# A change to a kernel

A Trainium2 kernel in Tile. Each change is traced through the code before it is run; then its result is given, and at the end why.

## The inputs

From the reference program:

~~~python
D_MODEL = 1024
BATCH = 1
SEQ = 256
DEPTH = 2
PL_DIM = 256
EPS = 1e-6
A_WIDTH = 512
A_GROUPS = 8
CONV_W = 3
SB_HEADS = 8
SB_HEAD_DIM = 64
SB_WIDTH = SB_HEADS * SB_HEAD_DIM
Q_BLOCK = 128
IN_EVEN = 3 * A_WIDTH + 3 * SB_WIDTH
MIX_EVEN = A_WIDTH + SB_WIDTH
C_WIDTH = 2048
C_GROUPS = 8
C_GROUP_DIM = C_WIDTH // C_GROUPS
CHUNK = 128
N_GROUPS = 4
EXP_PER_GROUP = 8
N_EXPERTS = N_GROUPS * EXP_PER_GROUP
TOP_K = 2
D_EXPERT = 256
N_EVEN = (DEPTH + 1) // 2
N_ODD = DEPTH // 2
kernel_name = "hybrid_conv_stickbreak_gmlp_hmoe"
_drawn_inputs = setup_inputs
def setup_inputs(seed: int = 0) -> dict:
    key = jax.random.key(seed)
    ks = jax.random.split(key, 24)
    D = D_MODEL
    return {
        "x": _nrm(ks[0], (BATCH, SEQ, D), 1.0),
        "p": _nrm(ks[1], (DEPTH, BATCH, SEQ, PL_DIM), 1.0),
        "norm_mix": _gain(ks[2], (DEPTH, D)),
        "norm_ffn": _gain(ks[3], (DEPTH, D)),
        "norm_pl": _gain(ks[4], (DEPTH, D)),
        "final_norm": _gain(ks[5], (D,)),
        "w_in_even": _nrm(ks[6], (N_EVEN, D, IN_EVEN), D ** -0.5),
        "conv_w_even": _nrm(ks[7], (N_EVEN, CONV_W, A_WIDTH), CONV_W ** -0.5),
        "w_out_even": _nrm(ks[8], (N_EVEN, MIX_EVEN, D), MIX_EVEN ** -0.5),
        "w_in_odd": _nrm(ks[9], (N_ODD, D, 2 * C_WIDTH), D ** -0.5),
        "g_v_odd": _gain(ks[10], (N_ODD, C_WIDTH)),
        "w_s_odd": _nrm(ks[11], (N_ODD, C_GROUPS, CHUNK, CHUNK), CHUNK ** -0.5),
        "b_s_odd": 1.0 + _nrm(ks[12], (N_ODD, C_GROUPS, CHUNK), 0.02),
        "w_out_odd": _nrm(ks[13], (N_ODD, C_WIDTH, D), C_WIDTH ** -0.5),
        "router_c": _nrm(ks[14], (DEPTH, D, N_GROUPS), D ** -0.5),
        "router_c_b": _nrm(ks[15], (DEPTH, N_GROUPS), 0.01),
        "router_f": _nrm(ks[16], (DEPTH, D, N_EXPERTS), D ** -0.5),
        "router_f_b": _nrm(ks[17], (DEPTH, N_EXPERTS), 0.01),
        "moe_w1": _nrm(ks[18], (DEPTH, N_EXPERTS, D, D_EXPERT), D ** -0.5),
        "moe_w3": _nrm(ks[19], (DEPTH, N_EXPERTS, D, D_EXPERT), D ** -0.5),
        "moe_w2": _nrm(ks[20], (DEPTH, N_EXPERTS, D_EXPERT, D), D_EXPERT ** -0.5),
        "w_pe": _nrm(ks[21], (DEPTH, PL_DIM, D), PL_DIM ** -0.5),
        "w_pg": _nrm(ks[22], (DEPTH, D, D), D ** -0.5),
    }
def setup_inputs(seed=0):
    import zlib
    import numpy as np
    out = dict(_drawn_inputs(seed))
    spreads = {}
    factors = {'norm_pl': 34.405,
     'final_norm': 7.271,
     'g_v_odd': 25.588,
     'b_s_odd': 17.959,
     'router_c_b': 24.66,
     'router_f_b': 3.669}
    for name, (base, spread) in spreads.items():
        noise = np.random.default_rng([zlib.crc32(name.encode()), seed]).standard_normal(out[name].shape)
        drawn = base * np.exp(spread * noise) if base else spread * noise
        out[name] = __import__('jax').numpy.asarray(drawn.astype(out[name].dtype))
    for name, factor in factors.items():
        out[name] = (out[name] * factor).astype(out[name].dtype)
    return out
~~~

## The kernel

This version passes the check below. Parts that the changes do not touch are left out, as marked.

~~~python
from contextlib import ExitStack
import concourse.bass as bass
import concourse.tile as tile
from concourse import mybir
from concourse.bass import ds
F32 = mybir.dt.float32
F32R = mybir.dt.float32r
BF16 = mybir.dt.bfloat16
I32 = mybir.dt.int32
AF = mybir.ActivationFunctionType
ALU = mybir.AluOpType
AX = mybir.AxisListType
P = 128
T = 256
D = 1024
KD = 8
EPS = 1e-6
NG = 4
EPG = 8
NE = 32
DE = 256
HEADS = 8
NEG = -1.0e30
BUFS = 14
SPARE = 4
UP_PIECES = 2
DOWN_PIECES = 2
MIX_PIECES = 1
AHEAD = 2
BIG_BUFS = 6
GROW_BUFS = 1
OVER_AT = 20
WARM = 26
EVEN_ENG = "aadada"
def body(tc, x, p, norm_mix, norm_ffn, norm_pl, final_norm,
         w_in_even, conv_w_even, w_out_even,
         w_in_odd, g_v_odd, w_s_odd, b_s_odd, w_out_odd,
         router_c, router_c_b, router_f, router_f_b,
         moe_w1, moe_w3, moe_w2, w_pe, w_pg, out, stop=None):
    nc = tc.nc
    ctx = ExitStack()
    ctx.enter_context(tc.manual_schedule())
    cp = ctx.enter_context(tc.tile_pool(name="cp", bufs=1))
    rawp = ctx.enter_context(tc.tile_pool(name="rawp", bufs=BUFS))
    bigp = ctx.enter_context(tc.tile_pool(name="bigp", bufs=BIG_BUFS))
    ap_ = ctx.enter_context(tc.tile_pool(name="actp", bufs=2))
    sp_ = ctx.enter_context(tc.tile_pool(name="smallp", bufs=2))
    pp = ctx.enter_context(tc.tile_pool(name="pp", bufs=2, space=bass.MemoryType.PSUM))
    def f(a):
        return a.bitcast(F32)
    def psum(name, tag="mm", dt=F32):
        n = 1024 if tag == "y" else 512
        return pp.tile([P, n], dt, name=name, tag=tag)
    def big(name, shape, dt=F32):
        return bigp.tile(shape, dt, name=name, tag="big")
    act_tag = {"att": "wa", "u": "wa", "sl": "wa", "ptok": "wa",
               "gt": "wb", "he": "wb",
               "hs": "wc", "yH": "wc", "gHL": "wc", "gTo": "wc",
               "rbc": "S", "rows": "ST", "grows": "ST", "jp": "S",
               "zc": "wd", "yL": "wd", "vsq": "wd", "Sov": "wd"}
    def act(name, shape, dt=F32):
        return ap_.tile(shape, dt, name=name, tag=act_tag.get(name, name),
                        bufs=1 if name == "junk" else 2)
    pairs = ("gts", "ss", "rstd", "msq")
    def small(name, shape, dt=F32):
        return sp_.tile(shape, dt, name=name, tag=name, bufs=2 if name in pairs else 1)
    loads, units = [], []
    pos = {"load": 0, "split": 0, "take": 0, "hold": 0}
    raws = {}
    done = {}
    def add_unit(srcs, eng="a", pieces=None):
        loads.append(srcs)
        width = sum(src.shape[1] * src.shape[2] for src, _ in srcs)
        units.append((width, eng, pieces or max(MIX_PIECES, len(srcs))))
    def emit_loads():
        while (pos["load"] < len(loads)
               and len(raws) + 2 * len(done) + 1 + SPARE + pos["hold"] <= BUFS):
            i = pos["load"]
            raw = rawp.tile([P, 2048], F32, name="raw", tag="raw")
            for src, o in loads[i]:
                a, b = src.shape[1], src.shape[2]
                nc.sync.dma_start(raw[:, o:o + a * b].rearrange("p (a b) -> p a b", b=b), src)
            raws[i] = raw
            pos["load"] += 1
    def split_pieces(i, apart=False):
        width, eng, pieces = units[i]
        wh = rawp.tile([P, 2048], F32R, name="wh", tag="raw")
        wl = rawp.tile([P, 2048], F32R, name="wl", tag="raw")
        raw = raws.pop(i)
        done[i] = (wh, wl)
        def hi(j):
            c = slice(j * width // pieces, (j + 1) * width // pieces)
            if eng == "a":
                nc.scalar.copy(wh[:, c], raw[:, c])
            else:
                nc.vector.tensor_copy(wh[:, c], raw[:, c])
        def lo(j):
            c = slice(j * width // pieces, (j + 1) * width // pieces)
            nc.vector.tensor_tensor(wl[:, c], raw[:, c], f(wh[:, c]), op=ALU.subtract)
        def piece(j):
            hi(j)
            lo(j)
        if apart:
            return [(lambda j=j: hi(j), lambda j=j: lo(j)) for j in range(pieces)]
        return [lambda j=j: piece(j) for j in range(pieces)]
    def ahead(n=None, between=None):
        while pos["split"] < min(pos["take"] + (AHEAD if n is None else n), len(units)):
            for i, pc in enumerate(split_pieces(pos["split"])):
                pc()
                if i == 0 and between is not None:
                    between()
                    between = None
            pos["split"] += 1
            emit_loads()
        if between is not None:
            between()
    def take(b, defer=False, keep=False):
        i = pos["take"]
        ahead(1 if defer else AHEAD + 1)
        pos["take"] += 1
        if not keep:
            for j in [j for j in done if j < i]:
                done.pop(j)
            emit_loads()
        return [w[:, 0:units[i][0]].rearrange("p (a b) -> p a b", b=b) for w in done[i]]
    def col_chunk(w, c0, parts=1, **kw):
        v = w[:, c0:c0 + 256].rearrange("(k p) n -> p k n", p=P)
        n = KD // parts
        add_unit([(v[:, i * n:(i + 1) * n, :], i * n * 256) for i in range(parts)],
                 **kw)
    def row_chunks(w, c0, eng="aa"):
        v = w[:, c0:c0 + 512].rearrange("(k p) n -> p k n", p=P)
        for k0 in (0, 4):
            add_unit([(v[:, k0:k0 + 4, :], 0)], eng[k0 // 4])
    def out_chunk(w, kt, **kw):
        add_unit([(w.rearrange("(k p) n -> p k n", p=P)[:, kt:kt + 2, :], 0)], **kw)
    def pe_chunk(li, n):
        add_unit([(w_pe[li].rearrange("(p j) n -> p j n", j=2)[:, :, n * 512:(n + 1) * 512], 0)])
    def moe_units(li):
        for e in range(NE + 1):
            if e < NE:
                for k0 in (0, 4):
                    add_unit([(w[li, e].rearrange("(p k) n -> p k n", k=KD)[:, k0:k0 + 4, :], o)
                              for w, o in ((moe_w1, 0), (moe_w3, 1024))], pieces=UP_PIECES)
            if e == NE:
                pe_chunk(li, 1)
            if e > 0:
                add_unit([(moe_w2[li, e - 1].rearrange("(p j) n -> p j n", j=2), 0)],
                         pieces=DOWN_PIECES)
# ... lines 150 to 154 left out
    for i in range(2):
        for j, c0 in enumerate((0, 1024, 512)):
            col_chunk(wi, c0 + 256 * i, eng=EVEN_ENG[3 * i + j])
    EVEN_ORDER = [4, 0, 6, 2]
    for i, kt in enumerate(EVEN_ORDER):
        out_chunk(wo, kt)
    pe_chunk(0, 0)
    def layer_units(li):
        moe_units(li)
        for c0 in (0, 512):
            row_chunks(w_pg[li], c0, "da" if c0 == 0 else "aa")
    layer_units(0)
    for b in range(4):
# ... lines 168 to 170 left out
    for i in range(8):
        out_chunk(w_out_odd[0], 2 * i)
        if i < 6:
            col_chunk(w_in_odd[0], 256 * (i + 2))
    pe_chunk(1, 0)
    layer_units(1)
    def mm3(ps, xs, ws, start, stop):
        n = len(xs)
        seq = ([(x[0], w[0]) for x, w in zip(xs, ws)] + [(x[1], w[0]) for x, w in zip(xs, ws)]
               + [(x[0], w[1]) for x, w in zip(xs, ws)])
        for i, (x, w) in enumerate(seq):
            nc.tensor.matmul(ps, x, w, start=start and i == 0, stop=stop and i == 3 * n - 1)
    h = cp.tile([P, 2, D], F32, name="h")
    def gain(row):
        g = cp.tile([P, D], F32, name="grow", tag="grow", bufs=GROW_BUFS)
        nc.gpsimd.dma_start(g, row.to_broadcast([P, D]))
        return g
    grows = act("grows", [8, P])
    rows = act("rows", [28, P])
    nc.sync.dma_start(h[:, 0], x[0, 0:P, :])
    nc.scalar.dma_start(grows, norm_mix[0].rearrange("(j c) -> j c", c=P))
    nc.sync.dma_start(h[:, 1], x[0, P:T, :])
    emit_loads()
    nc.scalar.dma_start(rows[0:12, :], conv_w_even[0].rearrange("i (j c) -> (i j) c", c=P))
    nc.scalar.dma_start(rows[12:28, :], g_v_odd[0].rearrange("(j c) -> j c", c=P))
    jp = act("jp", [P, P])
    nc.gpsimd.iota(jp, pattern=[[1, P]], base=0, channel_multiplier=-1,
                   allow_small_or_imprecise_dtypes=True)
    ident = cp.tile([P, P], F32, name="ident")
    nc.vector.tensor_scalar(ident, jp, 0.0, None, op0=ALU.is_equal)
    mhalf = cp.tile([P, 2], F32, name="mhalf")
    nc.vector.memset(mhalf, -0.5)
    ident_b = cp.tile([P, P], BF16, name="ident_b")
    nc.vector.tensor_copy(ident_b, ident)
    negmask = cp.tile([P, P], BF16, name="negmask")
    nc.vector.tensor_scalar(negmask, jp, 0.0, NEG, op0=ALU.is_le, op1=ALU.mult)
    negtri = cp.tile([P, P], F32, name="negtri")
    nc.vector.tensor_scalar(negtri, jp, 0.0, -1.0, op0=ALU.is_le, op1=ALU.mult)
    negones = cp.tile([P, P], F32, name="negones")
    nc.vector.memset(negones, -1.0)
    upper_b = cp.tile([P, P], BF16, name="upper_b")
    nc.vector.tensor_scalar(upper_b, jp, 0.0, None, op0=ALU.is_gt)
    ones_b = cp.tile([P, P], BF16, name="ones_b")
    nc.vector.memset(ones_b, 1.0)
    causal = cp.tile([P, P], F32, name="causal")
    nc.vector.tensor_scalar(causal, jp, 0.0, None, op0=ALU.is_ge)
    slots = cp.tile([P, P], F32, name="slots")
    nc.gpsimd.iota(slots, pattern=[[1, P]], base=0, channel_multiplier=0,
                   allow_small_or_imprecise_dtypes=True)
    desc = cp.tile([P, 2, 8], F32, name="desc")
    nc.gpsimd.iota(desc, pattern=[[0, 2], [-1, 8]], base=8, channel_multiplier=0,
                   allow_small_or_imprecise_dtypes=True)
    gbase = cp.tile([P, 2, NG], F32, name="gbase")
    nc.gpsimd.iota(gbase, pattern=[[0, 2], [256, NG]], base=0, channel_multiplier=0,
                   allow_small_or_imprecise_dtypes=True)
    gbase_b = cp.tile([P, 2, NG], BF16, name="gbase_b")
    nc.vector.tensor_copy(gbase_b, gbase)
    gcols = cp.tile([P, 8], F32, name="gcols")
    cols = cp.tile([P, 28], F32, name="cols")
    conv_c, gv_c = 0, 12
    def make_cols(dst, src, n, warm=0):
        tpc = psum("tpc", "tp")
        for _ in range(warm):
            nc.tensor.matmul(tpc[:, 128:256], ident_b, ident_b, start=True, stop=True)
        nc.tensor.transpose(tpc[:, 0:n], src, ident[0:n, 0:n])
        nc.vector.tensor_copy(dst, tpc[:, 0:n])
    def router_operands(li):
        wr = cp.tile([P, KD, 36], F32, name=f"wr{li}", tag="wr")
        nc.gpsimd.dma_start(wr[:, :, 0:NG], router_c[li].rearrange("(k p) n -> p k n", p=P))
        nc.gpsimd.dma_start(wr[:, :, NG:36], router_f[li].rearrange("(k p) n -> p k n", p=P))
        br = cp.tile([P, 36], F32, name=f"br{li}", tag="br", bufs=2)
        nc.gpsimd.dma_start(br[:, 0:NG], router_c_b[li:li + 1, :].to_broadcast([P, NG]))
        nc.gpsimd.dma_start(br[:, NG:36], router_f_b[li:li + 1, :].to_broadcast([P, NE]))
        return wr, br
    class Norm:
        def __init__(self, g, gained=True):
            self.ss = small("ss", [P, 2, 2])
            self.g = g
            self.hg = big("hg", [P, 2, D]) if gained else None
            self.r = None
        def gained(self, tt, n):
            c = slice(n * 512, (n + 1) * 512)
            nc.vector.tensor_tensor(self.hg[:, tt, c], h[:, tt, c], self.g[:, c], op=ALU.mult)
        def square(self, tt, n):
            c = slice(n * 512, (n + 1) * 512)
            junk = act("junk", [P, 512], BF16)
            nc.scalar.activation(junk, h[:, tt, c], AF.Square, scale=1.0 / 32.0,
                                 accum_out=self.ss[:, tt, n:n + 1])
        def quarter(self, tt, n):
            self.gained(tt, n)
            self.square(tt, n)
        def rstd(self, tts=(0, 1)):
            if self.r is None:
                self.r = small("rstd", [P, 2])
            s = slice(tts[0], tts[-1] + 1)
            rstd_of(self.r[:, s], self.ss[:, s, 0], self.ss[:, s, 1])
            return self.r
        def rows(self):
            ps = psum("rb", "tp")
            for tt in range(2):
                nc.tensor.transpose(ps[:, tt * P:(tt + 1) * P],
                                    self.r[:, tt:tt + 1].to_broadcast([P, P]), ident)
            rb = act("rbc", [P, T])
            nc.vector.tensor_copy(rb, ps[:, 0:T])
            return rb
    def rstd_of(r, a, b):
        e = small("msq", [P, 2])[:, 0:a.shape[1]]
        nc.vector.scalar_tensor_tensor(e, a, EPS, b, op0=ALU.add, op1=ALU.add)
        nc.gpsimd.tensor_tensor(r, e, mhalf[:, 0:a.shape[1]], op=ALU.pow)
    def turn(norm, tt, n, hi, lo):
        tp = psum("tp", "tp")
        for j in range(4):
            k = 4 * n + j
            nc.tensor.transpose(tp[:, j * P:(j + 1) * P], norm.hg[:, tt, k * P:(k + 1) * P], ident)
        tv = tp.rearrange("p (k t) -> p k t", t=P)
        dh = hi[:, 4 * n:4 * n + 4, tt * P:(tt + 1) * P]
        nc.scalar.copy(dh, tv)
        nc.vector.tensor_tensor(lo[:, 4 * n:4 * n + 4, tt * P:(tt + 1) * P], tv, f(dh),
                                op=ALU.subtract)
    def proj_cols(xH, xL, first=False):
        wh, wl = take(256)
        ps = psum("pc")
        seqs = []
        for c in range(2):
            s = slice(c * P, (c + 1) * P)
            o = ps[:, c * T:(c + 1) * T]
            seqs.append([[(o, w[:, k, s], xx[:, k, :]) for k in range(KD)]
                         for w, xx in ((wh, xH), (wh, xL), (wl, xH))])
        if first:
            seq = [m for i in range(3) for k in range(KD) for m in (seqs[0][i][k], seqs[1][i][k])]
        else:
            seq = [m for c in range(2) for i in range(3) for m in seqs[c][i]]
        for i, (o, w, xx) in enumerate(seq):
            st = i == 0 or (not first and i == 3 * KD)
            nc.tensor.matmul(o, w, xx, start=st, stop=True if first else i % (3 * KD) == 3 * KD - 1,
                             skip_group_check=first)
        return ps.rearrange("p (c t) -> p c t", t=T)
    def proj_rows(xH, xL, tag="mm", hook=None):
        pss = [psum("pr", tag)[:, 0:512] for _ in range(2)]
        for i in range(2):
            if i == 1 and hook is not None:
                hook()
            ahead()
            wh, wl = take(512, True)
            for tt in range(2):
                rows_part(pss[tt], xH, xL, wh, wl, i, tt, slice(0, 512))
        return pss
    def rows_part(ps, xH, xL, wh, wl, i, tt, c):
        s = slice(tt * P, (tt + 1) * P)
        mm3(ps, [(xH[:, 4 * i + k, s], xL[:, 4 * i + k, s]) for k in range(4)],
            [(wh[:, k, c], wl[:, k, c]) for k in range(4)], i == 0, i == 1)
    def out_acc(ps, ys, first, last, after=None, more=0):
        ahead(1 if last else AHEAD + 1 + more)
        wh, wl = take(D, True)
        for n in range(2):
            c = slice(n * 512, (n + 1) * 512)
            for tt in range(2):
                s = slice(tt * P, (tt + 1) * P)
                mm3(ps[tt][:, c], [(yH[:, s], yL[:, s]) for yH, yL in ys],
                    [(wh[:, j, c], wl[:, j, c]) for j in range(2)], first, last)
                if after is not None:
                    after(tt, n)
    def add_h(ps, tt, n):
        c = slice(n * 512, (n + 1) * 512)
        nc.vector.tensor_tensor(h[:, tt, c], h[:, tt, c], ps, op=ALU.add)
    def turn_plain(norm, tt, n, hT):
        tp = psum("tp", "tp")
        for j in range(4):
            k = 4 * n + j
            nc.tensor.transpose(tp[:, j * P:(j + 1) * P], norm.hg[:, tt, k * P:(k + 1) * P], ident)
        nc.scalar.copy(hT[:, 4 * n:4 * n + 4, tt * P:(tt + 1) * P],
                       tp.rearrange("p (k t) -> p k t", t=P))
    def finish_mixer(ops, ys, nxt, wr):
        hT = big("hT", [P, KD, T])
        lps = psum("lps", "mm")
        def logits(tt, n):
            for k in range(4 * n, 4 * n + 4):
                nc.tensor.matmul(lps[:, tt * 64:tt * 64 + 36], hT[:, k, tt * P:(tt + 1) * P],
                                 wr[:, k, :], start=(tt == 0 and k == 0), stop=True,
                                 skip_group_check=True)
        def after(tt, n):
            add_h(ops[tt][:, n * 512:(n + 1) * 512], tt, n)
            nxt.gained(tt, n)
            if n == 0 or tt == 0:
                nxt.square(tt, n)
            if (tt, n) == (0, 1):
                turn_plain(nxt, 0, 0, hT)
                turn_plain(nxt, 1, 0, hT)
        out_acc(ops, ys, False, True, after)
        turn_plain(nxt, 0, 1, hT)
        nxt.square(1, 1)
        nxt.rstd()
        logits(0, 0)
        logits(1, 0)
        (hi, lo), piece1 = split_pieces(pos["split"], apart=True)
        pos["split"] += 1
        hi()
        turn_plain(nxt, 1, 1, hT)
# ... lines 369 to 372 left out
    def bt(a):
        return a.unsqueeze(1).to_broadcast([P, 2, T])
    def even_mixer(norm, late_loads):
# ... lines 376 to 385 left out
        first = split_pieces(0, apart=True)
        pos["split"] = 1
        def view(a):
            return a.rearrange("p (a t) -> p a t", t=P)
# ... lines 390 to 394 left out
        first[0][0]()
        for k in range(KD):
            if k == 3:
                first[1][0]()
            nc.vector.scalar_tensor_tensor(view(xL[:, k, :]), xps[k // 2][:, k % 2],
                                           gcols[:, k:k + 1], view(f(xH[:, k, :])),
                                           op0=ALU.mult, op1=ALU.subtract)
        first[0][1]()
        first[1][1]()
        emit_loads()
        for n in range(2):
            norm.square(1, n)
        r = norm.rstd()
        late_loads()
        qk = big("qk", [P, 2, 4, T])
        ps = proj_cols(xH, xL, first=True)
        make_cols(cols, rows, 28)
        rb = norm.rows()
        nc.vector.scalar_tensor_tensor(qk[:, 0, 0:2, :], ps, 0.125, bt(rb), op0=ALU.mult,
                                       op1=ALU.mult)
        ps = proj_cols(xH, xL)
        nc.vector.scalar_tensor_tensor(qk[:, 0, 2:4, :], ps, 0.125, bt(rb), op0=ALU.mult,
                                       op1=ALU.mult)
        rb2 = act("rbc", [P, T])
        nc.vector.tensor_tensor(rb2, rb, rb, op=ALU.mult)
        for i in range(2):
            ps = proj_cols(xH, xL)
            nc.vector.tensor_tensor(qk[:, 1, 2 * i:2 * i + 2, :], ps, bt(rb), op=ALU.mult)
        vps = proj_rows(xH, xL)
        ahead()
        pT = turn_p(late["p"])
        v = big("v", [P, 2, 512])
        for tt in range(2):
            nc.scalar.activation(v[:, tt], vps[tt], AF.Copy, scale=r[:, tt:tt + 1])
        yH = big("yH", [P, 8, T], F32R)
        yL = big("yL", [P, 8, T], F32R)
        zs, sps, aTs = {}, {}, {}
        def att_z(hp):
            z = pp.tile([P, 2, 512], F32, name="z", tag="y")
            for i in range(2):
                rr = slice(i * 64, (i + 1) * 64)
                kT = qk[rr, 1, hp, :]
                qT = qk[rr, 0, hp, :]
                nc.tensor.matmul(z[:, i, 0:256], kT[:, 0:P], qT, start=True, stop=True)
                nc.tensor.matmul(z[:, i, 256:384], kT[:, P:T], qT[:, P:T], start=False, stop=True,
                                 skip_group_check=True)
                nc.tensor.matmul(z[:, i, 0:128], ident_b, negmask, start=False, stop=True,
                                 skip_group_check=True)
                nc.tensor.matmul(z[:, i, 256:384], ident_b, negmask, start=False, stop=True,
                                 skip_group_check=True)
            zs[hp] = z
        def att_soft(hps):
            for i, hp in enumerate(hps):
                zv = zs[hp][:, :, 0:384]
                sps[hp] = act("att", [P, 2, 384])
                if i == 0:
                    nc.scalar.activation(sps[hp], zv, AF.Abs)
                else:
                    nc.vector.tensor_scalar(sps[hp], zv, -1.0, None, op0=ALU.mult)
                    nc.vector.tensor_tensor(sps[hp], zv, sps[hp], op=ALU.max)
            for hp in hps:
                nc.scalar.activation(sps[hp], sps[hp], AF.Exp, scale=-1.0)
            for hp in hps:
                nc.scalar.activation(sps[hp], sps[hp], AF.Ln, bias=1.0)
            for hp in hps:
                nc.vector.scalar_tensor_tensor(sps[hp], zs[hp][:, :, 0:384], 0.0, sps[hp],
                                               op0=ALU.max, op1=ALU.add)
        def att_sum(hp):
            z, sp = zs[hp], sps[hp]
            for i in range(2):
                nc.tensor.matmul(z[:, i, 0:256], negtri, sp[:, i, 0:256], start=False, stop=True,
                                 skip_group_check=True)
                nc.tensor.matmul(z[:, i, 128:256], negones, sp[:, i, 256:384], start=False,
                                 stop=True, skip_group_check=True)
                nc.tensor.matmul(z[:, i, 256:384], negtri, sp[:, i, 256:384], start=False,
                                 stop=True, skip_group_check=True)
            nc.scalar.activation(sp, z[:, :, 0:384], AF.Exp)
            aTs[hp] = sp
        def att_av(hp):
            aT = aTs[hp]
            yb = psum("yb", "tp").rearrange("p (i t) -> p i t", t=T)
            for i in range(2):
                vs = slice(hp * P, (hp + 1) * P)
                nc.tensor.matmul(yb[:, i, :], v[:, 0, vs], aT[:, i, 0:256], start=True, stop=True)
                nc.tensor.matmul(yb[:, i, 128:256], v[:, 1, vs], aT[:, i, 256:384], start=False,
                                 stop=True, skip_group_check=True)
            for i in range(2):
                rr = slice(i * 64, (i + 1) * 64)
                nc.scalar.copy(yH[rr, 4 + hp, :], yb[rr, i, :])
                nc.vector.tensor_tensor(yL[rr, 4 + hp, :], yb[rr, i, :], f(yH[rr, 4 + hp, :]),
                                        op=ALU.subtract)
        def conv(gps, hs, i):
            zc = act("zc", [P, 2, T + 2])
            nc.vector.memset(zc[:, :, 0:2], 0.0)
            nc.vector.tensor_tensor(zc[:, :, 2:T + 2], gps, hs, op=ALU.mult)
            acc = act("hs", [P, 2, T])
            for c in range(2):
                j = 2 * i + c
                nc.vector.tensor_scalar(acc[:, c], zc[:, c, 0:T], cols[:, conv_c + j:conv_c + j + 1], None,
                                        op0=ALU.mult)
                for w in (1, 2):
                    nc.vector.scalar_tensor_tensor(acc[:, c], zc[:, c, w:T + w],
                                                   cols[:, conv_c + 4 * w + j:conv_c + 4 * w + j + 1],
                                                   acc[:, c],
                                                   op0=ALU.mult, op1=ALU.add)
            nc.vector.tensor_tensor(acc, acc, bt(rb), op=ALU.mult)
            return acc
        def conv_out(bps, acc, i):
            nc.vector.tensor_tensor(acc, bps, acc, op=ALU.mult)
            nc.scalar.copy(yH[:, 2 * i:2 * i + 2, :], acc)
            nc.vector.tensor_tensor(yL[:, 2 * i:2 * i + 2, :], acc, f(yH[:, 2 * i:2 * i + 2, :]),
                                    op=ALU.subtract)
        for i in range(2):
            pair = (2 * i, 2 * i + 1)
            for hp in pair:
                att_z(hp)
            att_soft(pair)
            hps = proj_cols(xH, xL)
            hs = act("hs", [P, 2, T])
            nc.vector.tensor_tensor(hs, hps, bt(rb2), op=ALU.mult)
            gps = proj_cols(xH, xL)
            for hp in pair:
                att_sum(hp)
            acc = conv(gps, hs, i)
            bps = proj_cols(xH, xL)
            for hp in pair:
                att_av(hp)
            conv_out(bps, acc, i)
        ops = [psum("ops", "y") for _ in range(2)]
        nxt = Norm(late["g"])
        for i, kt in enumerate(EVEN_ORDER):
            ys = [(yH[:, kt + j, :], yL[:, kt + j, :]) for j in range(2)]
            if i < 3:
                out_acc(ops, ys, i == 0, False, more=i == 2)
            if i == 3:
                lps, piece1 = finish_mixer(ops, ys, nxt, late["r"][0])
        return nxt, lps, piece1, pT
    def odd_mixer(norm, xH, xL, w_sT, b_bc, make_w_sT, g_next, ptok, wr, hook):
        rb = None
        v = [big("v0", [P, 4, 512]), big("v1", [P, 4, 512])]
        ssp = small("ssp", [P, 2, 4])
        for b in range(4):
            pss = proj_rows(xH, xL, ("mm", "y")[b % 2], hook=hook if b == 0 else None)
            if b == 0:
                r = norm.rstd()
            if b == 1:
                rb = norm.rows()
            if b == 2:
                make_w_sT()
                pT = turn_p(ptok)
            for tt in range(2):
                nc.scalar.activation(v[tt][:, b, :], pss[tt], AF.Gelu_apprx_tanh,
                                     scale=r[:, tt:tt + 1])
                sq = act("junk", [P, 512], BF16)
                nc.vector.scalar_tensor_tensor(sq, v[tt][:, b, :], 1.0 / 2048, v[tt][:, b, :],
                                               op0=ALU.mult, op1=ALU.mult,
                                               accum_out=ssp[:, tt, b:b + 1])
        def proj_u():
            ups = proj_cols(xH, xL)
            u = act("u", [P, 2, T])
            nc.vector.tensor_tensor(u, ups, bt(rb), op=ALU.mult)
            nc.scalar.activation(u, u, AF.Gelu_apprx_tanh)
            return u
        ss = small("ssv", [P, 2, 2])
        nc.vector.tensor_tensor(ss, ssp[:, :, 0:2], ssp[:, :, 2:4], op=ALU.add)
        rv = small("rv", [P, 2])
        rstd_of(rv, ss[:, :, 0], ss[:, :, 1])
# ... lines 562 to 564 left out
        def gate(i, u):
            gps = psum("gps", "tp").rearrange("p (j t) -> p j t", t=T)
            for j in range(2):
                dt = 2 * i + j
                for c in range(2):
                    vs = slice((dt % 4) * P, (dt % 4) * P + P)
                    nc.tensor.matmul(gps[:, j, c * P:(c + 1) * P], v[c][:, dt // 4, vs],
                                     wms[:, c, i, :], start=True, stop=True)
            gt = act("gt", [P, 2, T])
            for j in range(2):
                dt = 2 * i + j
                bb = b_bc[:, i, :].unsqueeze(1).to_broadcast([P, 2, P])
                nc.vector.scalar_tensor_tensor(
                    gt[:, j, :].rearrange("p (c t) -> p c t", t=P),
                    gps[:, j, :].rearrange("p (c t) -> p c t", t=P),
                    cols[:, gv_c + dt:gv_c + 1 + dt], bb, op0=ALU.mult, op1=ALU.add)
            nc.vector.tensor_tensor(gt, gt, u, op=ALU.mult)
            yH = act("yH", [P, 2, T], F32R)
            yL = act("yL", [P, 2, T], F32R)
            nc.scalar.copy(yH, gt)
            nc.vector.tensor_tensor(yL, gt, f(yH), op=ALU.subtract)
            return [(yH[:, j, :], yL[:, j, :]) for j in range(2)]
        u = proj_u()
# ... lines 588 to 591 left out
        for i in range(8):
            ys_next = gate(i + 1, u) if i < 7 else None
            if i < 7:
                out_acc(ops, ys, i == 0, False, more=i == 6)
            else:
                lps, piece1 = finish_mixer(ops, ys, nxt, wr)
            if i < 6:
# ... lines 599 to 601 left out
    def turn_p(ptok):
        pH = cp.tile([P, 2, T], F32R, name="pH", tag="pH")
        pL = cp.tile([P, 2, T], F32R, name="pL", tag="pL")
        for tt in range(2):
            tp = psum("tp", "tp")
            for k in range(2):
                nc.tensor.transpose(tp[:, k * P:(k + 1) * P], ptok[:, tt, k::2], ident)
            tv = tp[:, 0:256].rearrange("p (k t) -> p k t", t=P)
            dh = pH[:, :, tt * P:(tt + 1) * P]
            nc.scalar.copy(dh, tv)
            nc.vector.tensor_tensor(pL[:, :, tt * P:(tt + 1) * P], tv, f(dh), op=ALU.subtract)
        return pH, pL
    def embed(pT, wpe, pe, n, tt):
        pH, pL = pT
        wh, wl = wpe
        s = slice(tt * P, (tt + 1) * P)
        ps = psum("peps", "tp")
        mm3(ps, [(pH[:, j, s], pL[:, j, s]) for j in range(2)],
            [(wh[:, j, :], wl[:, j, :]) for j in range(2)], True, True)
        nc.scalar.copy(pe[:, tt, n * 512:(n + 1) * 512], ps)
    def moe(li, norm, lps, piece1, br, pT, g_next):
        hg = norm.hg
# ... lines 624 to 626 left out
        def bc(a, n):
            return a.unsqueeze(2).to_broadcast([P, 2, n])
        def first_max(vals, n, tagp):
            m = small(tagp + "m", [P, 2])
            nc.vector.tensor_reduce(m, vals, axis=AX.X, op=ALU.max)
            eq = small(tagp + "e", [P, 2, n])
            nc.vector.tensor_tensor(eq, vals, bc(m, n), op=ALU.is_equal)
            nc.vector.tensor_tensor(eq, eq, desc[:, :, 0:n], op=ALU.mult)
            fm = small(tagp + "f", [P, 2])
            nc.vector.tensor_reduce(fm, eq, axis=AX.X, op=ALU.max)
            oh = small(tagp + "o", [P, 2, n])
            nc.vector.tensor_tensor(oh, eq, bc(fm, n), op=ALU.is_equal)
            return m, oh
# ... lines 640 to 644 left out
        for tt in range(2):
            nc.vector.scalar_tensor_tensor(lg[:, tt], lps[:, tt * 64:tt * 64 + 36], r[:, tt:tt + 1],
                                           br, op0=ALU.mult, op1=ALU.add)
        wpe = take(512, True)
        embed(pT, wpe, pe, 0, 0)
        piece1[0]()
# ... lines 651 to 661 left out
        for tt in range(2):
            o = rps[:, 4 * tt:4 * tt + 4]
            nc.tensor.matmul(o, ones_b[0:1, :], gbase_b[0:1, 0, :], start=(tt == 0), stop=True,
                             skip_group_check=True)
            for a in range(tt + 1):
                nc.tensor.matmul(o, ones_b if a < tt else upper_b, Gb[:, a, :], start=False,
                                 stop=True, skip_group_check=True)
        for a in range(2):
            nc.tensor.matmul(rps[:, 8:12], ones_b, Gb[:, a, :], start=False, stop=True,
                             skip_group_check=True)
        embed(pT, wpe, pe, 0, 1)
        G = small("G", [P, 2, NG])
        nc.vector.tensor_copy(G, Gb)
        ec = small("ec", [P, 2, NG])
        nc.vector.tensor_tensor(ec, lc, bc(mc, NG), op=ALU.subtract)
        nc.scalar.activation(ec, ec, AF.Exp)
        pr = small("pr", [P, 2, NG, EPG])
        nc.vector.tensor_tensor(pr, lg[:, :, NG:36].rearrange("p a (g e) -> p a g e", e=EPG),
                                G.unsqueeze(3).to_broadcast([P, 2, NG, EPG]), op=ALU.mult)
        nc.vector.tensor_tensor(rsel, rps[:, 0:8].rearrange("p (a b) -> p a b", b=NG), G,
                                op=ALU.mult)
        nc.vector.tensor_reduce(key, rsel, axis=AX.X, op=ALU.add)
        def select(gi, tt):
            if gi not in Ss:
                Ss[gi] = act("S", [P, 2, P], F32R)
            nc.vector.tensor_scalar(Ss[gi][:, tt], slots,
                                    keys[:, tt, gi:gi + 1] if gi else key[:, tt:tt + 1], None,
                                    op0=ALU.is_equal)
        xgH = big("xgH", [P, 2, KD, P], F32R)
        xgL = big("xgL", [P, 2, KD, P], F32R)
        def gather(S, b, tag="tp"):
            gat = psum("gat", tag)
            for k in range(4):
                for tt in range(2):
                    nc.tensor.matmul(gat[:, k * P:(k + 1) * P], hg[:, tt, 4 * b + k::KD],
                                     f(S)[:, tt], start=(tt == 0), stop=(tt == 1))
            return gat[:, 0:512].rearrange("p (k t) -> p k t", t=P)
        def keep(gat, gi, b):
            ks = slice(4 * b, 4 * b + 4)
            nc.scalar.copy(xgH[:, gi % 2, ks, :], gat)
            nc.vector.tensor_tensor(xgL[:, gi % 2, ks, :], gat, f(xgH[:, gi % 2, ks, :]),
                                    op=ALU.subtract)
        select(0, 0)
        select(0, 1)
        gat0 = gather(Ss[0], 0, "y")
        gat1 = gather(Ss[0], 1, "y")
        lsel = small("lsel", [P, 2, EPG])
        nc.vector.tensor_reduce(lsel, pr.rearrange("p a g e -> p a e g"), axis=AX.X, op=ALU.add)
        m1, E1 = first_max(lsel, EPG, "f1")
        l2 = small("l2", [P, 2, EPG])
        nc.vector.scalar_tensor_tensor(l2, E1, NEG, lsel, op0=ALU.mult, op1=ALU.add)
        nc.vector.tensor_tensor(lsel, lsel, bc(m1, EPG), op=ALU.subtract)
        nc.scalar.activation(lsel, lsel, AF.Exp)
        piece1[1]()
        keep(gat0, 0, 0)
        nc.scalar.activation(small("warm", [P, 1]), mhalf[:, 0:1], AF.Silu)
        m2, E2 = first_max(l2, EPG, "f2")
        nc.vector.tensor_tensor(E1, E1, E2, op=ALU.add)
        nc.vector.tensor_tensor(lsel, lsel, E1, op=ALU.mult)
        keep(gat1, 0, 1)
        zf = small("zf", [P, 2])
        nc.vector.tensor_reduce(zf, lsel, axis=AX.X, op=ALU.add)
        zc = small("zcs", [P, 2])
        nc.vector.tensor_reduce(zc, ec, axis=AX.X, op=ALU.add)
        nc.vector.tensor_tensor(zf, zf, zc, op=ALU.mult)
        rz = small("rz", [P, 2])
# ... lines 728 to 730 left out
        comb = cp.tile([P, 2, NG * EPG + 1], F32, name="comb", tag="comb")
# ... lines 732 to 735 left out
        keys = small("keys", [P, 2, NG])
        nc.vector.tensor_tensor(keys, bc(key, NG), gbase, op=ALU.subtract)
        rk = small("rk", [P, NG])
        nc.vector.tensor_copy(rk, rps[:, 8:12])
        def up(e, half):
            gi = e // EPG
            if half == 0:
                hps[e] = psum("hps", "mm")
            wh, wl = [w.rearrange("p (w k) n -> p w k n", w=2) for w in take(DE, True)]
            mm3(hps[e].rearrange("p (w n) -> p w n", w=2),
                [(xgH[:, gi % 2, 4 * half + k, :], xgL[:, gi % 2, 4 * half + k, :])
                 for k in range(4)],
                [(wh[:, :, k, :], wl[:, :, k, :]) for k in range(4)], half == 0, half == 1)
        def gather_group(gi, b):
            keep(gather(Ss[gi], b), gi, b)
        kov = small("kov", [P, 2])
        cmi = small("cmi", [P, 1], I32)
        def beyond():
            cmax = small("cmax", [P, 1])
            nc.vector.tensor_reduce(cmax, rk, axis=AX.X, op=ALU.max)
            nc.vector.tensor_copy(cmi, cmax)
            nc.vector.tensor_tensor(rsel, gbase, G, op=ALU.mult)
            nc.vector.tensor_reduce(kov, rsel, axis=AX.X, op=ALU.add)
            nc.vector.scalar_tensor_tensor(kov, key, -128.0, kov, op0=ALU.add, op1=ALU.subtract)
        def slot_rows(S, gi, name):
            n = EPG if gi is not None else NE
            c0 = EPG * gi if gi is not None else 0
            ps = psum("sl", "tp")
            for o, c, m in ((0, c0, n), (n, NE, 1)):
# ... lines 765 to 770 left out
            nc.vector.tensor_copy(gt, ps[:, 0:n + 1])
            st = act("ST", [P, T], F32R)
            nc.scalar.copy(st, ps[:, 128:128 + T])
            return gt, st
        def scatter(st, oH, oL, tt, n):
            s = slice(tt * P, (tt + 1) * P)
            c = slice(n * 512, (n + 1) * 512)
            ps = psum("sc", "tp")
            nc.tensor.matmul(ps, st[:, s], oH[:, c], start=True, stop=False)
            nc.tensor.matmul(ps, st[:, s], oL[:, c], start=False, stop=True)
            add_h(ps, tt, n)
        def hidden(e, split=True):
            gts = state[e // EPG][0]
            sl = act("sl", [P, DE])
            nc.scalar.activation(sl, hps[e][:, 0:DE], AF.Silu, scale=gts[:, EPG:EPG + 1])
            he = act("he", [P, DE])
            nc.vector.scalar_tensor_tensor(he, sl, gts[:, e % EPG:e % EPG + 1],
                                           hps[e][:, DE:2 * DE], op0=ALU.mult, op1=ALU.mult)
            if split:
                ahead()
            return he
        def turn_hidden(he):
            tp = psum("htp", "tp")
            for j in range(2):
                nc.tensor.transpose(tp[:, j * P:(j + 1) * P], he[:, j::2], ident)
            gs = act("gHL", [P, 4, P], F32R)
            tv = tp[:, 0:256].rearrange("p (j t) -> p j t", t=P)
            nc.scalar.copy(gs[:, 0:2], tv)
            nc.vector.tensor_tensor(gs[:, 2:4], tv, f(gs[:, 0:2]), op=ALU.subtract)
            return gs[:, 0:2], gs[:, 2:4]
        def down(e, gH, gL, after=None, keep=False):
            gi = e // EPG
            if e % EPG == 0:
                ys[gi] = psum("yps", "y")
            wh, wl = take(D, True, keep)
            for n in range(2):
                c = slice(n * 512, (n + 1) * 512)
                mm3(ys[gi][:, c], [(gH[:, j, :], gL[:, j, :]) for j in range(2)],
                    [(wh[:, j, c], wl[:, j, c]) for j in range(2)],
                    e % EPG == 0, e % EPG == EPG - 1)
                if after is not None:
                    after(n)
        def group_out(gi, n, o):
            c = slice(n * 512, (n + 1) * 512)
            nc.scalar.copy(o[:, 0, c], ys[gi][:, c])
            nc.vector.tensor_tensor(o[:, 1, c], ys[gi][:, c], f(o[:, 0, c]), op=ALU.subtract)
        extra = []
        def pop():
            if extra:
                extra.pop(0)()
        def queue_in(gi):
            def c():
                state[gi] = slot_rows(Ss[gi], gi, "gts")
            extra.extend([lambda: select(gi, 0), lambda: select(gi, 1), lambda: gather_group(gi, 0),
                          lambda: gather_group(gi, 1), c])
        def queue_out(gi, o):
            st = state[gi][1]
            for n in range(2):
                for tt in range(2):
                    extra.append(lambda tt=tt, n=n: scatter(st, o[:, 0], o[:, 1], tt, n))
        def overflow():
            cnt = nc.values_load(cmi[0:1, 0:1], min_val=0, max_val=T)
            with tc.If(cnt > P):
                S = act("Sov", [P, 2, P], F32R)
# ... lines 835 to 842 left out
                with tc.For_i(0, NE, 1) as ei:
                    def whole(w, k):
                        t = rawp.tile([P, 2048], F32, name="wo", tag="raw")
                        t = t.rearrange("p (a b) -> p a b", a=k)
                        nc.sync.dma_start(t, w[li, ds(ei, 1)].rearrange(
                            "o (p k) n -> p (o k) n", k=k))
                        return t
# ... lines 850 to 930 left out
        def after(n):
            c = slice(n * 512, (n + 1) * 512)
            nc.scalar.copy(oF[:, c], ys[NG - 1][:, c])
            if n == 0:
                embed(pT, wpe, pe, 1, 1)
# ... lines 936 to 938 left out
        sums = {}
# ... lines 940 to 956 left out
    def per_layer(norm, pe, xH, xL, g_next, turn_next=None):
        r = norm.r
        nxt = Norm(g_next())
        def hook0():
            for t in range(2):
                turn(norm, t, 1, xH, xL)
        def hook1():
            if turn_next is not None:
                for t in range(2):
                    turn_next(nxt, t, 0)
        def sigmoid(ps, tt, m=512):
            gt = act("gt", [P, 512])[:, 0:m]
            nc.scalar.activation(gt, ps, AF.Sigmoid, scale=r[:, tt:tt + 1])
            return gt
        def gated(gt, tt, c):
            nc.vector.tensor_tensor(gt, gt, pe[:, tt, c], op=ALU.mult)
            nc.vector.tensor_tensor(h[:, tt, c], h[:, tt, c], gt, op=ALU.add)
        def quarters(pss, n):
            gts = [sigmoid(pss[tt], tt) for tt in range(2)]
            for tt in range(2):
                gated(gts[tt], tt, slice(n * 512, (n + 1) * 512))
                nxt.quarter(tt, n)
# ... lines 979 to 988 left out
        rr = small("rfin", [P, 2])
# ... lines 990 to 995 left out
        gts = [sigmoid(pss[0], 0), sigmoid(pss[1], 1, 256)]
        def scale(tt, c, act):
            c = slice(*c)
            if act:
                nc.scalar.activation(nxt.hg[:, tt, c], nxt.hg[:, tt, c], AF.Copy,
                                     scale=rr[:, tt:tt + 1])
            else:
                nc.vector.tensor_scalar(nxt.hg[:, tt, c], nxt.hg[:, tt, c], rr[:, tt:tt + 1], None,
                                        op0=ALU.mult)
        def send(tt):
            nc.sync.dma_start(out[0, tt * P:(tt + 1) * P, :], nxt.hg[:, tt])
# ... lines 1007 to 1025 left out
    def load_p(li):
        t = act("ptok", [P, 2, 256])
        nc.gpsimd.dma_start(t, p[li, 0].rearrange("(a t) d -> t a d", t=P))
        return t
    late = {}
    def late_loads():
        late["p"] = load_p(0)
        late["r"] = router_operands(0)
        late["g"] = gain(norm_ffn[0:1, :])
# ... lines 1035 to 1037 left out
    def turn_next(nxt, tt, n):
        if not xT:
            xT["h"] = big("xTH1", [P, KD, T], F32R)
            xT["l"] = big("xTL1", [P, KD, T], F32R)
        turn(nxt, tt, n, xT["h"], xT["l"])
# ... lines 1043 to 1051 left out
    def make_w_sT():
        for g0 in (0, 4):
            tp = psum("wtp", "tp")
            for k in range(4):
                nc.tensor.transpose(tp[:, k * P:(k + 1) * P], w_raw[:, g0 + k, :], ident)
            nc.vector.tensor_tensor(w_sT[:, g0:g0 + 4, :], tp.rearrange("p (k t) -> p k t", t=P),
                                    causal.unsqueeze(1).to_broadcast([P, 4, P]), op=ALU.mult)
    def hook():
        for t in range(2):
            turn_next(norm, t, 1)
# ... lines 1062 to 1066 left out
_INS = ['x', 'p', 'norm_mix', 'norm_ffn', 'norm_pl', 'final_norm', 'w_in_even', 'conv_w_even',
        'w_out_even', 'w_in_odd', 'g_v_odd', 'w_s_odd', 'b_s_odd', 'w_out_odd', 'router_c',
        'router_c_b', 'router_f', 'router_f_b', 'moe_w1', 'moe_w3', 'moe_w2', 'w_pe', 'w_pg']
def kernel(**inputs):
# ... lines 1071 to 1075 left out
    for name in _INS:
        a = np.ascontiguousarray(inputs[name])
        arrays[f"in_{name}_dram"] = a
        args.append(nc.dram_tensor(f"in_{name}_dram", a.shape, mybir.dt.from_np(a.dtype),
                                   kind="ExternalInput").ap())
    args.append(nc.dram_tensor("out_0_dram", (1, T, D), F32, kind="ExternalOutput").ap())
# ... lines 1082 to 1086 left out
~~~

## The check

Each version is built for the chip and then run in the instruction-level simulator with its race detector on. The run must end, and the outputs must be finite and agree with the reference within bounds. A version can fail by a data race, a semaphore race, a deadlock, NaN or inf, wrong values, a read of memory that it has not written, or a refusal by the build. The simulator fills memory that was never written with NaN and refuses most reads of bytes that still belong to an earlier tile. Tile gives a tile its slot at its first write; tiles of one tag take their slots in the order in which the code first writes them, while other ready work may be reordered; a deadlock over slots is found when the kernel is built.

## Change 1, to the kernel above

~~~diff
--- before.py
+++ after.py
@@ -65,7 +65,7 @@
     def small(name, shape, dt=F32):
         return sp_.tile(shape, dt, name=name, tag=name, bufs=2 if name in pairs else 1)
     loads, units = [], []
-    pos = {"load": 0, "split": 0, "take": 0, "hold": 0}
+    pos = {"load": 0, "split": 0, "take": 0, "hold": 2}
     raws = {}
     done = {}
     def add_unit(srcs, eng="a", pieces=None):
@@ -204,10 +204,10 @@
     nc.vector.tensor_copy(ident_b, ident)
     negmask = cp.tile([P, P], BF16, name="negmask")
     nc.vector.tensor_scalar(negmask, jp, 0.0, NEG, op0=ALU.is_le, op1=ALU.mult)
-    negtri = cp.tile([P, P], F32, name="negtri")
+    negtri = cp.tile([P, P], F32R, name="negtri")
     nc.vector.tensor_scalar(negtri, jp, 0.0, -1.0, op0=ALU.is_le, op1=ALU.mult)
-    negones = cp.tile([P, P], F32, name="negones")
-    nc.vector.memset(negones, -1.0)
+    negones = cp.tile([P, P], F32R, name="negones")
+    nc.vector.tensor_scalar(negones, jp, 0.0, -1.0, op0=ALU.mult, op1=ALU.add)
     upper_b = cp.tile([P, P], BF16, name="upper_b")
     nc.vector.tensor_scalar(upper_b, jp, 0.0, None, op0=ALU.is_gt)
     ones_b = cp.tile([P, P], BF16, name="ones_b")
@@ -428,25 +428,25 @@
             nc.scalar.activation(v[:, tt], vps[tt], AF.Copy, scale=r[:, tt:tt + 1])
         yH = big("yH", [P, 8, T], F32R)
         yL = big("yL", [P, 8, T], F32R)
-        zs, sps, aTs = {}, {}, {}
+        zs, sps, xs = {}, {}, {}
+        def part(a, i, b):
+            return a[:, 256 * i:256 * i + 256] if b == 0 else a[:, 512 + 128 * i:640 + 128 * i]
         def att_z(hp):
-            z = pp.tile([P, 2, 512], F32, name="z", tag="y")
-            for i in range(2):
-                rr = slice(i * 64, (i + 1) * 64)
-                kT = qk[rr, 1, hp, :]
-                qT = qk[rr, 0, hp, :]
-                nc.tensor.matmul(z[:, i, 0:256], kT[:, 0:P], qT, start=True, stop=True)
-                nc.tensor.matmul(z[:, i, 256:384], kT[:, P:T], qT[:, P:T], start=False, stop=True,
-                                 skip_group_check=True)
-                nc.tensor.matmul(z[:, i, 0:128], ident_b, negmask, start=False, stop=True,
-                                 skip_group_check=True)
-                nc.tensor.matmul(z[:, i, 256:384], ident_b, negmask, start=False, stop=True,
-                                 skip_group_check=True)
+            z = pp.tile([P, 1024], F32, name="z", tag="y")
+            for n, pair in enumerate((((0, 0), (1, 1)), ((1, 0), (0, 1)))):
+                for i, b in pair:
+                    rr = slice(i * 64, (i + 1) * 64)
+                    nc.tensor.matmul(part(z, i, b), qk[rr, 1, hp, b * P:b * P + P],
+                                     qk[rr, 0, hp, b * P:T], start=(n == 0), stop=True,
+                                     skip_group_check=True)
+                for i, b in pair:
+                    nc.tensor.matmul(part(z, i, b)[:, 0:P], ident_b, negmask, start=False,
+                                     stop=True, skip_group_check=True)
             zs[hp] = z
         def att_soft(hps):
             for i, hp in enumerate(hps):
-                zv = zs[hp][:, :, 0:384]
-                sps[hp] = act("att", [P, 2, 384])
+                zv = zs[hp][:, 0:768]
+                sps[hp] = act("att", [P, 768])
                 if i == 0:
                     nc.scalar.activation(sps[hp], zv, AF.Abs)
                 else:
@@ -457,26 +457,31 @@
             for hp in hps:
                 nc.scalar.activation(sps[hp], sps[hp], AF.Ln, bias=1.0)
             for hp in hps:
-                nc.vector.scalar_tensor_tensor(sps[hp], zs[hp][:, :, 0:384], 0.0, sps[hp],
+                nc.vector.scalar_tensor_tensor(sps[hp], zs[hp][:, 0:768], 0.0, sps[hp],
                                                op0=ALU.max, op1=ALU.add)
+                x = rawp.tile([P, 2048], F32R, name="spx", tag="raw")
+                xs[hp] = [x[:, 0:768], x[:, 768:1536]]
+                nc.scalar.copy(xs[hp][0], sps[hp])
+                nc.vector.tensor_tensor(xs[hp][1], sps[hp], f(xs[hp][0]), op=ALU.subtract)
         def att_sum(hp):
-            z, sp = zs[hp], sps[hp]
-            for i in range(2):
-                nc.tensor.matmul(z[:, i, 0:256], negtri, sp[:, i, 0:256], start=False, stop=True,
+            z = zs[hp]
+            late = z[:, 0:512].rearrange("p (i t) -> p i t", t=T)[:, :, P:T]
+            for x in xs[hp]:
+                x2 = x[:, 512:768].rearrange("p (i t) -> p i t", t=P)
+                nc.tensor.matmul(z[:, 0:512], negtri, x[:, 0:512], start=False, stop=True,
                                  skip_group_check=True)
-                nc.tensor.matmul(z[:, i, 128:256], negones, sp[:, i, 256:384], start=False,
-                                 stop=True, skip_group_check=True)
-                nc.tensor.matmul(z[:, i, 256:384], negtri, sp[:, i, 256:384], start=False,
-                                 stop=True, skip_group_check=True)
-            nc.scalar.activation(sp, z[:, :, 0:384], AF.Exp)
-            aTs[hp] = sp
+                nc.tensor.matmul(late, negones, x2, start=False, stop=True,
+                                 skip_group_check=True)
+                nc.tensor.matmul(z[:, 512:768], negtri, x[:, 512:768], start=False, stop=True,
+                                 skip_group_check=True)
+            nc.scalar.activation(sps[hp], z[:, 0:768], AF.Exp)
         def att_av(hp):
-            aT = aTs[hp]
+            aT = sps[hp]
             yb = psum("yb", "tp").rearrange("p (i t) -> p i t", t=T)
             for i in range(2):
                 vs = slice(hp * P, (hp + 1) * P)
-                nc.tensor.matmul(yb[:, i, :], v[:, 0, vs], aT[:, i, 0:256], start=True, stop=True)
-                nc.tensor.matmul(yb[:, i, 128:256], v[:, 1, vs], aT[:, i, 256:384], start=False,
+                nc.tensor.matmul(yb[:, i, :], v[:, 0, vs], part(aT, i, 0), start=True, stop=True)
+                nc.tensor.matmul(yb[:, i, 128:256], v[:, 1, vs], part(aT, i, 1), start=False,
                                  stop=True, skip_group_check=True)
             for i in range(2):
                 rr = slice(i * 64, (i + 1) * 64)
@@ -520,6 +525,7 @@
             for hp in pair:
                 att_av(hp)
             conv_out(bps, acc, i)
+        pos["hold"] = 0
         ops = [psum("ops", "y") for _ in range(2)]
         nxt = Norm(late["g"])
         for i, kt in enumerate(EVEN_ORDER):
~~~

### Trace

1. The hunks in order.
 - `pos["hold"]` starts at 2, which tightens the load limit on the 14-slot tag "raw".
 - `negtri` and `negones` become F32R, and `negones` is made by `tensor_scalar` from `jp` instead of by memset.
 - `part` is new. `z` becomes `[P, 1024]` of tag "y" (two PSUM banks, A and B), with a new column layout and a new start pattern.
 - `att` becomes `[P, 768]`. `spx` tiles of tag "raw" hold a high and a low half of the softplus.
 - `att_sum` uses three F32R matmuls per half, and `att_av` reads through `part`.
 - `pos["hold"] = 0` is set after the attention loop.

2. Column map. `part(z,0,0)`=0:256 and `part(z,1,0)`=256:512 lie in bank A. `part(z,0,1)`=512:640 and `part(z,1,1)`=640:768 lie in bank B. Each bank is 512 fp32, so no output crosses a bank. Operands for b=0 are k 0:128 and q 0:256, giving N=256; for b=1 they are k 128:256 and q 128:256, giving N=128. These match the output widths and the old code's blocks.

3. Are the accumulate bits right with `start=(n == 0)`? Trip n=0: (0,0) starts bank A, clearing its bits and setting those of 0:256; (1,1) starts bank B and sets 640:768. The masks then add onto 0:128 and 640:768, whose bits are set. Trip n=1, no start: (1,0) writes 256:512, whose bits are clear, so it overwrites; (0,1) does the same on 512:640. The masks add on 256:384 and 512:640. The PSUM page of the Trainium skill says that a `first_mm` clears the whole bank over the quadrants written and that a later matmul overwrites where the bit is clear. Only one start is issued per bank, before everything else there, so no partial sum is lost. Columns 768:1024 are neither written nor read: `zs[hp][:, 0:768]`.

4. Row tiles. Operands for i=0 sit in partitions 0-63 and for i=1 in 64-127, so K=64 matmuls run in different row tiles. The same skill page warns that different row tiles must not write one bank at the same time. Do any adjacent ones?
 - Issue order: (0,0) row tile 0 to A; (1,1) row tile 64 to B; full-row mask to A; full-row mask to B; (1,0) row tile 64 to A; (0,1) row tile 0 to B; two full-row masks.
 - The adjacent half-row pairs go to different banks. Between the two half-row writes to A stand (1,1) and both K=128 masks, which occupy all rows. The same holds for B.
 - The skill's TensorE page says matmuls start and complete in program order. That alone does not exclude overlap, but a full-row matmul uses every row group that the earlier one and the later one need. The arrangement keeps the two row tiles apart. Some doubt stays over how strictly a detector treats the pair.

5. Softplus. `zv` is `[P, 768]` contiguous across A and half of B; the old read also spanned both banks. The `max` and the `scalar_tensor_tensor` each have one PSUM input and one SBUF input, which is legal. A masked element is about -1e30: Exp gives 0, Ln(1) gives 0, and max gives 0. The softplus is finite.

6. `spx` contents. `nc.scalar.copy(xs[hp][0], sps[hp])` writes 0:768 and the subtract writes 768:1536. `att_sum` reads only `x[:, 0:512]` and `x[:, 512:768]` of each half, so every byte read was written; 1536:2048 is never read. The F32R producers are a ScalarE copy and a VectorE subtract, the same forms as `wh` and `wl`.

7. `att_sum` shapes.
 - `negtri` times `x[:, 0:512]` writes 512 columns in bank A, the limit for one matmul.
 - `late` is `[P, 2, 128]`, columns 128:256 and 384:512, and `x2` is `[P, 2, 128]` from 512:768, so the head index agrees.
 - `negtri` on 512:768 stays in bank B.
 - All target bits were set in step 3, so these add. High plus low restores the softplus to about the fp32 value, and the weights 0 and -1 are exact.

 Both operands are F32R, so dtypes are not mixed. Nothing else printed reads `negtri` or `negones`.

8. `negones` is `jp * 0.0 + -1.0`. `jp` is a finite iota, so the result is -1 everywhere. `jp` is written before and is still read later by `upper_b` and `causal`, so its tile is live.

9. In-place Exp. `nc.scalar.activation(sps[hp], z[:, 0:768], AF.Exp)` overwrites `sps` after the copy and the subtract have read it; that is a tracked write after read. `att_av` then reads `part(aT, i, 0)` (256) and `part(aT, i, 1)` (128), which match the `yb` columns 0:256 and 128:256.

10. Names. `late` in `att_sum` is local to that function, and the outer dict is still read as `late["g"]` in `even_mixer`. `x` in `att_soft` and `pair` in `att_z` are local too. No capture breaks.

11. Slots of tag "raw": does the tag fill? A load needs raws + 2·done + 1 + 4 + 2 ≤ 14, so at most 8 are live after a load.
 - First trips: eight loads. Splitting three units leaves 5 raws and 3 done, 11 slots, with 12 at the peak while the third raw is being read. No `spx` exists yet.
 - Takes 1 to 3: each splits one and pops one, so raws fall 4, 3, 2 with 3 done. At the fourth projection this is 8 slots and no load is issued (8 + 7 = 15).
 - First trip of `proj_rows`: after the pop done is 2 and raws are 2, so 4+2+7=13 and then 14 admit two loads.
 - Attention, steady state: 3 done and 2 raws make 8. One split adds two slots while its raw is still live, making 10. Two `spx` make 12 ≤ 14.

12. Second pair: two more `spx` are first written at `att_soft` of i=1. The first two were last read in `att_sum` of i=0, earlier in program order, so they can be released without waiting on anything later. No cycle arises. The `y` tag still has two `z` tiles per pair, released by their Exp before the next `att_z`.

13. Does the smaller load window starve a split (`raws.pop(i)` on an unloaded unit)? With 3 done and raws t+2 and t+3 present, the next take splits t+2 and then loads one. After `hold` returns to 0, `out_acc` with `more=1` asks for four ahead. The first split after `hold` returns to 0 calls `emit_loads` with the old limit 14, where 1+8+5=14 still admits a load, and later pops admit more. A raw is always there.

14. Space: `rawp` keeps 14 slots of the same size, `att` stays 768 fp32 per partition, and F32R is the same width as F32. No SBUF growth.

15. Weighing. Bits, shapes, layout, dtypes, slot counts and names all close. The riskiest new access is the (1,0) score matmul into bank A, which a different row tile wrote earlier; the full-row mask line `nc.tensor.matmul(part(z, i, b)[:, 0:P], ident_b, negmask, ...)` between the two trips separates them. The forecast is a pass, with a PSUM conflict there as the main residual risk.

Verdict before the run: it passes the check (chance of passing: 85 in 100).

### Result

The version failed with a data race.

~~~text
PsumBankConflict: PSUM bank conflict (core 0): PE WRITE(z_540) and the earlier PE WRITE(z_540) both use PSUM bank 2, partitions 0-31, and nothing orders them: the earlier instruction is PE instruction #317 and engine PE is only synchronized with PE instructions through #264. PSUM collision: two Tensor Engine matmuls from different row tiles (stationary operands at SBUF partitions 0 and 64, tiling mode 64x128) write the same PSUM bank quadrant (partitions 0-127 and 0-127) without ordering. The PE array runs different row tiles of one tiling mode concurrently; on trn2 this is NRT error 1004 (PSUM_COLLISION) at 4 or more fp32 columns per matmul and silently wrong sums at 1-2 columns.
Prior Instruction I-541 :  PE Matmult out=[dt.float32@z_540_set:[[1024, 128], [1, 256]]] in=[dt.float32@qk_228_set:[[2048, 64], [1, 256]], dt.float32@qk_228_set+1024:[[2048, 64], [1, 128]]] start_tensor_calc=True stop_tensor_calc=True tile_size=(64, 128) tile_position=(0, 0) 
Current Instruction I-545 :  PE Matmult out=[dt.float32@z_540_set+256:[[1024, 128], [1, 256]]] in=[dt.float32@qk_228_set+131072:[[2048, 64], [1, 256]], dt.float32@qk_228_set+132096:[[2048, 64], [1, 128]]] start_tensor_calc=False stop_tensor_calc=True tile_size=(64, 128) tile_position=(64, 0) 
~~~

## Trying a fix

The message pairs I-541, row tile (0, 0), output `z_540` columns 0:256, with I-545, row tile (64, 0), columns 256:512. Both write PSUM bank 2, and PE has synchronized with its own work only through #264. They are the scores `(0, 0)` and `(1, 0)`: `rr` selects partitions 0-63 or 64-127, and the b=0 branch of `part` puts both heads in the first 512 columns. The b=1 branch mixes the heads in the second bank too. The masks between are TensorE instructions in the same queue, which order nothing across row tiles. The new column map set this off. A repair must give each bank one row tile. Grouping columns by head does so without a wait inside the scores, and keeps the F32R high and low halves.

~~~diff
--- before.py
+++ after.py
@@ -431,12 +431,12 @@
         zs, sps, xs = {}, {}, {}
         def part(a, i, b):
-            return a[:, 256 * i:256 * i + 256] if b == 0 else a[:, 512 + 128 * i:640 + 128 * i]
+            return a[:, i, 0:256] if b == 0 else a[:, i, 256:384]
         def att_z(hp):
-            z = pp.tile([P, 1024], F32, name="z", tag="y")
-            for n, pair in enumerate((((0, 0), (1, 1)), ((1, 0), (0, 1)))):
+            z = pp.tile([P, 2, 512], F32, name="z", tag="y")
+            for pair in (((0, 0), (0, 1)), ((1, 0), (1, 1))):
                 for i, b in pair:
                     rr = slice(i * 64, (i + 1) * 64)
                     nc.tensor.matmul(part(z, i, b), qk[rr, 1, hp, b * P:b * P + P],
-                                     qk[rr, 0, hp, b * P:T], start=(n == 0), stop=True,
+                                     qk[rr, 0, hp, b * P:T], start=(b == 0), stop=True,
                                      skip_group_check=True)
                 for i, b in pair:
@@ -446,6 +446,6 @@
         def att_soft(hps):
             for i, hp in enumerate(hps):
-                zv = zs[hp][:, 0:768]
-                sps[hp] = act("att", [P, 768])
+                zv = zs[hp][:, :, 0:384]
+                sps[hp] = act("att", [P, 2, 384])
                 if i == 0:
                     nc.scalar.activation(sps[hp], zv, AF.Abs)
@@ -458,22 +458,20 @@
                 nc.scalar.activation(sps[hp], sps[hp], AF.Ln, bias=1.0)
             for hp in hps:
-                nc.vector.scalar_tensor_tensor(sps[hp], zs[hp][:, 0:768], 0.0, sps[hp],
+                nc.vector.scalar_tensor_tensor(sps[hp], zs[hp][:, :, 0:384], 0.0, sps[hp],
                                                op0=ALU.max, op1=ALU.add)
                 x = rawp.tile([P, 2048], F32R, name="spx", tag="raw")
-                xs[hp] = [x[:, 0:768], x[:, 768:1536]]
+                xs[hp] = [x[:, o:o + 768].rearrange("p (i t) -> p i t", t=384)
+                          for o in (0, 768)]
                 nc.scalar.copy(xs[hp][0], sps[hp])
                 nc.vector.tensor_tensor(xs[hp][1], sps[hp], f(xs[hp][0]), op=ALU.subtract)
         def att_sum(hp):
             z = zs[hp]
-            late = z[:, 0:512].rearrange("p (i t) -> p i t", t=T)[:, :, P:T]
             for x in xs[hp]:
-                x2 = x[:, 512:768].rearrange("p (i t) -> p i t", t=P)
-                nc.tensor.matmul(z[:, 0:512], negtri, x[:, 0:512], start=False, stop=True,
-                                 skip_group_check=True)
-                nc.tensor.matmul(late, negones, x2, start=False, stop=True,
-                                 skip_group_check=True)
-                nc.tensor.matmul(z[:, 512:768], negtri, x[:, 512:768], start=False, stop=True,
-                                 skip_group_check=True)
-            nc.scalar.activation(sps[hp], z[:, 0:768], AF.Exp)
+                for i in range(2):
+                    nc.tensor.matmul(z[:, i, 0:384], negtri, x[:, i, :], start=False, stop=True,
+                                     skip_group_check=True)
+                    nc.tensor.matmul(z[:, i, 128:256], negones, x[:, i, 256:384], start=False,
+                                     stop=True, skip_group_check=True)
+            nc.scalar.activation(sps[hp], z[:, :, 0:384], AF.Exp)
         def att_av(hp):
             aT = sps[hp]
~~~

Head 0 now writes scores only to the first bank of `z`, head 1 only to the second, so no bank receives both row tiles. Each bank starts once and its 384 used columns are written before accumulation. Slot counts and tile sizes stay unchanged. F32R matmuls of 384 and 128 columns are new, as are the rearranged halves of `spx`. A numeric fault hidden by the race is the remaining risk, but the sums keep the original kernel's block arithmetic. Chance of passing: 88 in 100.

The patched version passed the check.

The run confirms the patched version: each bank of `z` takes one head's scores, so it cures the sharing itself without a wait; it was not run on a chip. It gives up the packing of both heads into one 512-column `negtri` matmul, so `att_sum` issues four matmuls per half instead of three. The mirrored pair in the second bank is mended by the same column map, though no run tested it alone. The try says that a repair must give each bank one row tile; that is too strict, since a synchronization between the two row tiles' writes would also satisfy the rule. Its statement that the masks order nothing across row tiles is what the check reports, not something measured on a chip.

## Why change 1 failed

The rule that decides the case is in the Trainium skill's PSUM page and in the message: different row tiles must not write one bank at the same time, and software must order them. Before the change `z[:, i, ...]` gave head i, and with it row tile i, its own bank of 512 fp32.

The skill records error 1004 or wrong sums for such overlap; whether the full-row masks in between would prevent it on a chip is unclear here.

The trace in hindsight. Step 4 went wrong. It found the exact pair and quoted the warning, then closed it with "The arrangement keeps the two row tiles apart". That took an intervening K=128 matmul as an order between two row tiles, although the step itself conceded that program order does not exclude overlap. Writing the bank of `part(z, 0, 0)` and `part(z, 1, 0)` beside `rr` shows two row tiles in one bank with no wait between. Step 15 repeats the error when it says that the full-row mask line between the two trips separates them.

Step 11 also miscounts. After `proj_rows` and its following `ahead()`, 3 raws and 3 done remain, 9 slots, not 8. Two `spx` and one split in progress make 13, not 12. That still fits 14, and the patched version, which leaves these counts alone, builds and passes. Steps 3 and 6 to 9 hold for the version that they trace.

To carry over. When a change repacks PSUM columns of matmuls that run in different row tiles, such as K=64 operands at partitions 0 and 64, list the bank beside the row tile for every write. Two row tiles of one tiling mode in one bank quadrant need an explicit order, and a full-row matmul issued between them was not accepted as one here.
